# A change to a kernel

A Trainium2 kernel in Tile. Each change is traced through the code before it is run; then its result is given, and at the end why.

## The inputs

From the reference program:

~~~python
D_MODEL = 2048
BATCH = 1
SEQ = 512
DEPTH = 1
DEC_BATCH = 8
DEC_SEQ = 8
PAST_LEN = 512
PAGE_SIZE = 128
RET_HEADS = 4
RET_DK = 256
RET_DV = 256
RET_WIDTH = RET_HEADS * RET_DV
RET_CHUNK = 128
NSA_HEADS = 16
NSA_KV = 4
NSA_REP = NSA_HEADS // NSA_KV
HEAD_DIM = 64
NSA_WIDTH = NSA_HEADS * HEAD_DIM
CMP_LEN = 32
CMP_STRIDE = 16
CMP_HIDDEN = 256
SEL_BLK = 64
SEL_TOPK = 16
WINDOW = 512
WIN_QBLK = 128
SEL_QBLK = 32
SCALE = HEAD_DIM ** -0.5
D_MIX = RET_WIDTH + NSA_WIDTH
SPLITS = (RET_HEADS * RET_DK, RET_HEADS * RET_DK, RET_WIDTH, RET_WIDTH, NSA_WIDTH, 6 * NSA_KV * HEAD_DIM, 3 * NSA_HEADS)
D_IN = sum(SPLITS)
D_FF = 5632
CONV_W = 3
EPS = 1e-6
kernel_name = 'retnet_nsa_hymba_convffn_step'
_drawn_inputs = setup_inputs
def setup_inputs(seed: int = 0) -> dict:
    key = jax.random.key(seed)
    ks = iter(jax.random.split(key, 32))
    def nrm(shape, scale):
        return jax.random.normal(next(ks), shape, jnp.float32) * scale
    n_pages = PAST_LEN // PAGE_SIZE
    n_used = DEC_BATCH * n_pages
    n_pool = n_used + max(1, n_used // 4)
    win_buf = min(WINDOW, PAST_LEN)
    L = DEPTH
    return {
        'x_prompt': nrm((BATCH, SEQ, D_MODEL), 1.0),
        'x_sample': nrm((DEC_BATCH, DEC_SEQ, D_MODEL), 1.0),
        'cache_kv': nrm((L, n_pool, PAGE_SIZE, 4, NSA_KV, HEAD_DIM), 1.0),
        'cache_win': nrm((L, DEC_BATCH, win_buf, 2, NSA_KV, HEAD_DIM), 1.0),
        'state_ret': nrm((L, DEC_BATCH, RET_HEADS, RET_DK, RET_DV), 0.5),
        'state_conv': nrm((L, DEC_BATCH, CONV_W - 1, 2 * D_FF), 1.0),
        'page_table': jax.random.permutation(next(ks), n_pool)[:n_used].reshape(DEC_BATCH, n_pages).astype(jnp.int32),
        'g_attn': 1.0 + nrm((L, D_MODEL), 0.1),
        'w_in': nrm((L, D_MODEL, D_IN), D_MODEL ** -0.5),
        'q_norm': 1.0 + nrm((L, HEAD_DIM), 0.1),
        'k_norm_cmp': 1.0 + nrm((L, HEAD_DIM), 0.1),
        'k_norm_slc': 1.0 + nrm((L, HEAD_DIM), 0.1),
        'k_norm_win': 1.0 + nrm((L, HEAD_DIM), 0.1),
        'cmp_pe': nrm((L, 2, CMP_LEN, HEAD_DIM), 0.5),
        'cmp_w1': nrm((L, 2, CMP_LEN, HEAD_DIM, CMP_HIDDEN), (CMP_LEN * HEAD_DIM) ** -0.5),
        'cmp_b1': nrm((L, 2, CMP_HIDDEN), 0.01),
        'cmp_w2': nrm((L, 2, CMP_HIDDEN, HEAD_DIM), CMP_HIDDEN ** -0.5),
        'cmp_b2': nrm((L, 2, HEAD_DIM), 0.01),
        'ret_gn': 1.0 + nrm((L, RET_HEADS, RET_DV), 0.1),
        'w_out': nrm((L, D_MIX, D_MODEL), D_MIX ** -0.5),
        'g_ffn': 1.0 + nrm((L, D_MODEL), 0.1),
        'w_up': nrm((L, D_MODEL, 2 * D_FF), D_MODEL ** -0.5),
        'conv_w': nrm((L, CONV_W, 2 * D_FF), CONV_W ** -0.5),
        'conv_b': nrm((L, 2 * D_FF), 0.01),
        'w_down': nrm((L, D_FF, D_MODEL), D_FF ** -0.5),
    }
def setup_inputs(seed=0):
    import zlib
    import numpy as np
    out = dict(_drawn_inputs(seed))
    spreads = {}
    factors = {'q_norm': 3.494, 'k_norm_cmp': 8.0, 'cmp_b1': 8.0, 'cmp_b2': 8.0, 'conv_b': 8.0}
    for name, (base, spread) in spreads.items():
        noise = np.random.default_rng([zlib.crc32(name.encode()), seed]).standard_normal(out[name].shape)
        drawn = base * np.exp(spread * noise) if base else spread * noise
        out[name] = __import__('jax').numpy.asarray(drawn.astype(out[name].dtype))
    for name, factor in factors.items():
        out[name] = (out[name] * factor).astype(out[name].dtype)
    return out
~~~

## The kernel

This version passes the check below. Parts that the changes do not touch are left out, as marked.

~~~python
from collections import deque
from contextlib import ExitStack
import numpy as np
import concourse.bass as bass
from concourse import mybir
from concourse.bass import ds
F32 = mybir.dt.float32
F32R = mybir.dt.float32r
I32 = mybir.dt.int32
AF = mybir.ActivationFunctionType
ALU = mybir.AluOpType
AX = mybir.AxisListType
PSUM = bass.MemoryType.PSUM
DRAM = bass.MemoryType.DRAM
NT = 576
NP = 512
HB = 288
D_FF = 5632
EPS = 1e-6
FW = 594
WAIT, NOW = object(), object()
# ... lines 22 to 25 left out
class Stream:
    def __init__(self, k, raw_bufs, ahead):
        self.k = k
        self.raws = {}
        self.raw_order = []
        self.raw_tiles = {}
        self.chunks = []
        self.loaded = 0
        self.prepped = self.split = 0
        self.late = None
        self.used = 0
        self.raw_bufs = raw_bufs
        self.ahead = ahead
        self.parts = {}
        self.last_use = {}
    def add(self, key, ap, shape, sub):
        if key not in self.raws:
            self.raws[key] = (ap, shape)
            self.raw_order.append(key)
# ... lines 45 to 51 stand in the diff
        self.k.nc.sync.dma_start(out=t, in_=ap)
        self.raw_tiles[key] = t
# ... lines 54 to 61 stand in the diff
        lo = self.k.wpool.tile([128, 4, w], F32R, name="wlo", tag="wlo", bufs=self.ahead)
        self.k.nc.scalar.activation(hi, src, AF.Copy)
        self._lo()
        self.late = (hi, lo, src)
        self.parts[self.prepped] = (hi, lo)
        self.prepped += 1
    def _lo(self):
        if self.late:
            hi, lo, src = self.late
            self.k.nc.vector.tensor_tensor(lo, src, hi.bitcast(F32), ALU.subtract)
            self.late = None
# ... lines 73 to 82 stand in the diff
        if j >= self.split:
            self._lo()
        return self.parts.pop(j)
    def prep_to(self, n):
        while self.prepped < min(len(self.chunks), n):
            self._prep()
class Clock:
    def __init__(self):
        self.at = {"pe": 0.0, "dve": 0.0, "act": 0.0, "pool": 0.0, "sync": 0.0}
        self.written, self.read = {}, {}
        self.last = 0.0
    def issue(self, eng, outs, ins, cost, dma=0.0):
# ... lines 95 to 101 left out
        self.at[eng] = t + cost
# ... lines 103 to 111 left out
class Engine:
    def __init__(self, eng, clock, name, cost):
        self._eng, self._clock, self._name, self._cost = eng, clock, name, cost
    def __getattr__(self, f):
# ... lines 116 to 119 left out
        def call(*a, **kw):
            dma = f == "dma_start"
            c = 0.0 if dma else self._cost(f, a, kw)
            outs = [kw["out"] if "out" in kw else a[0]] + [kw[n] for n in ("accum_out",) if n in kw]
# ... lines 124 to 164 left out
        self.gen, self.time, self.last, self.eng, self.done = gen, time, last, "pe", False
class Kern:
# ... lines 167 to 171 left out
        self.threads = []
        self.flags = set()
        self.free = {}
        self.slots = {}
        self.held = set()
    def spawn(self, gen, now=False, first=False):
        k = self.clock
        th = Thread(gen, k.last + 180, k.last)
        self.threads.insert(0, th) if first else self.threads.append(th)
        if now:
            self.step(th)
        return th
    def join(self, *ths):
        while not all(t.done for t in ths):
            yield WAIT
    def step(self, th):
        k = self.clock
        while True:
# ... lines 190 to 214 left out
            else:
                t = k.ready(d) if d != 0 else th.last
# ... lines 217 to 222 left out
    def pump(self):
        k = self.clock.at
        for _ in range(6):
            if max(k["dve"], k["act"]) - k["pe"] > self.backlog:
                return
            for th in list(self.threads):
                if self.runs(th) and self.step(th):
                    break
# ... lines 231 to 244 stand in the diff
            return True
        return False
    def give(self, what):
        self.free[what] += 1
    def act(self, out, in_, func=AF.Copy, **kw):
        return self.nc.scalar.activation(out, in_, func, **kw)
    def sub(self, out, a, b):
        return self.nc.vector.tensor_tensor(out, a, b, ALU.subtract)
    def split(self, hi, lo, src):
        self.act(hi, src)
        self.sub(lo, src, hi.bitcast(F32))
    def split_ps(self, hi, lo, src, p):
        self.held.add(p.tensor.name)
        return self.spawn(self._split(hi, lo, src, p), first=True)
    def split_sb(self, hi, lo, src):
        return self.spawn(self._split(hi, lo, src), first=True)
    def _split(self, hi, lo, src, p=None):
# ... lines 262 to 273 left out
    def tr(self, out, in_):
        k = in_.shape[0]
        self.nc.tensor.transpose(out, in_, self.ident[:k, :k])
    def z(self, name="z"):
        return self.zpool.tile([128, NT], F32, name=name, tag="z")
    def ps(self, tag, shape=(128, 512)):
        t = self.psum.tile(list(shape), F32, name=tag, tag=tag, bufs=PSB[tag])
        self.slots.setdefault(tag, deque(maxlen=PSB[tag])).append(t.tensor.name)
        return t
# ... lines 283 to 289 left out
    def want(self, tag, shape=(128, 512), hold=False):
        yield tag
        while self.slot_free(tag) + 180 > self.clock.at["pe"]:
            yield tag
        t = self.ps(tag, shape)
        if hold:
            self.held.add(t.tensor.name)
        return t
    def done(self, t):
        self.held.discard(t.tensor.name)
    def zp(self):
        free = self.slot_free("zp")
        t = self.ps("zp", (128, 1024))
        self.clock.read[t.tensor.name] = free
        return t
    @staticmethod
    def halves(ps):
        return ps.rearrange("p (a b) -> p a b", a=2)[:, :, :HB]
    @staticmethod
    def h2(t):
# ... lines 310 to 324 stand in the diff
                    last = q == nq - 1 and i == 3
                    for n, (w, x) in enumerate(((hi, ahi), (lo, ahi), (hi, alo))):
                        for h in range(2):
                            self.mm(o[:M, 512 * h:512 * h + HB], w[:, i, :M], x[:, HB * h:HB * h + HB],
                                    first and n == 0, last and n == 2)
                        if n < 2:
                            self.pump()
# ... lines 332 to 338 stand in the diff
        ids = []
        for h in range(len(kts) // 8):
            r = kts[8 * h] * 128
            ap = w[r:r + 1024, c0:c0 + M].rearrange("(k p) c -> p k c", p=128)
            for s in range(2):
                ids.append(self.st.add((key, c0, h), ap, (8, M), lambda t, s=s: t[:, 4 * s:4 * s + 4, :]))
        return ids
    def add_pair(self, w, kts, c0, c1, key):
        ids = ([], [])
        for h in range(len(kts) // 8):
            r = kts[8 * h] * 128
            for s in range(2):
                for n, c in enumerate((c0, c1)):
# ... lines 352 to 373 stand in the diff
        nc.vector.memset(self.half, 0.0)
        for h in range(2):
# ... lines 376 to 437 stand in the diff
        if scale is None:
            self.nc.vector.tensor_tensor(self.h2(z[:M]), self.halves(ps)[:M], r, ALU.mult)
        else:
            self.nc.vector.scalar_tensor_tensor(self.h2(z[:M]), self.halves(ps)[:M], scale, r,
                                                op0=ALU.mult, op1=ALU.mult)
        return z
    def gates_done(self, ps):
        nc = self.nc
# ... lines 446 to 448 left out
        self.gsc = self.dram("gsc", (48, 64))
        nc.gpsimd.dma_start(out=self.gsc, in_=z[:48, NP:NT])
        self.gt = self.ppool.tile([128, 4, 48], F32, name="gt")
        yield "pe", z
        p = yield from self.want("fa", hold=True)
# ... lines 454 to 458 left out
    def norms(self, sq, w, sel, n):
# ... lines 460 to 487 left out
        outs = []
# ... lines 489 to 515 left out
    def kv_done(self, kind, gp, ps):
# ... lines 517 to 570 left out
    def add_post(self, gen):
        self.spawn(gen, now=True, first=True)
    def compress(self):
        nc, a = self.nc, self.a
        kv = a["cache_kv"][0].rearrange("n (p t) k g d -> n p t k (g d)", t=2)
        with ExitStack() as es:
# ... lines 577 to 600 left out
            for c in range(2):
# ... lines 602 to 604 left out
                for q in range(5):
                    if q < 4:
                        raws.append(pool.tile([128, 4, 256], F32, name="w1r", tag="pc", bufs=2))
# ... lines 608 to 613 left out
                for ch in range(3):
# ... lines 615 to 622 left out
                    ths = []
                    for s in range(3):
# ... lines 625 to 631 left out
                        for gp in range(2):
# ... lines 633 to 641 left out
                            else:
                                xr = self.z("xr")
# ... lines 644 to 715 left out
    def put_mix(self, kt, c0, src, w):
        hi, lo = self.zr("mh"), self.zr("ml")
# ... lines 718 to 756 left out
    def att_group(self, pool, st, g, dc, blk):
# ... lines 758 to 760 left out
        def load(kind, n):
            ld = pool.tile([128, 512], F32, name="ld", tag="ld", bufs=2)
            if kind == "v":
                nc.sync.dma_start(out=ld[:, :256].rearrange("p (a b) -> p a b", a=4),
                                  in_=self.vs[n, gp].rearrange("p (a b) -> p a b", a=4)[:, :, hs])
            elif kind == "q":
                for s in range(2):
                    nc.sync.dma_start(out=ld[64 * s:64 * s + 64],
                                      in_=self.qs[2 * g + n // 2][64 * (n % 2):64 * (n % 2) + 64])
            else:
                for s in range(2):
                    nc.sync.dma_start(out=ld[64 * s:64 * s + 64], in_=self.ks[n, gp][hs])
            return ld
# ... lines 774 to 891 left out
        ths = []
# ... lines 893 to 906 left out
        self.spawn(self.att_values(pool, st, g, r, half, spans, P, m, ths), first=True)
# ... lines 908 to 922 left out
        self.act(m, m, scale=-1.0)
# ... lines 924 to 969 left out
            st["mix"] = pool.tile([128, 512], F32, name="mx", tag="mx", bufs=2)
# ... lines 971 to 989 left out
            pool = es.enter_context(self.tc.tile_pool(name="dec", bufs=1, side="right"))
            st = {}
            bias = pool.tile([128, 552 + 520], F32, name="bias")
# ... lines 993 to 1045 left out
    def dec_scores(self, pool, st, b, bias, qf, kn, gd, md):
# ... lines 1047 to 1053 left out
        for br in range(2):
# ... lines 1055 to 1058 left out
            ths = [thq]
# ... lines 1060 to 1088 left out
        self.spawn(self.dec_values(pool, st, b, P, m, late, mr, gd, md), first=True)
    def dec_bias(self, P, p, bias, m, br, hf, w):
# ... lines 1091 to 1093 left out
        add = lambda c0, c1, col: self.nc.vector.tensor_tensor_reduce(
# ... lines 1095 to 1100 left out
    def dec_values(self, pool, st, b, P, m, late, mr, gd, md):
# ... lines 1102 to 1126 left out
        ths = [self.split_ps(pm[0], pm[1], p[:48, :128], p)]
# ... lines 1128 to 1130 left out
        for br in range(2):
# ... lines 1132 to 1135 left out
            c0 = (0, 560)[br]
# ... lines 1137 to 1169 left out
    def ret_done(self, kind, h, half, ps):
        nc = self.nc
        z = self.ev(ps, scale=0.0625 if kind == "k" else None)
        key = (kind, h)
        if half == 0:
            self.rd[key] = self.dram(f"r{kind}{h}", (128, 2 * NT))
        d = self.rd[key]
        if kind in "qk":
            if half == 0:
                self.rx1 = z
                return
            x1 = self.rx1
            yield 0
            t1, t2 = self.z("t1"), self.z("t2")
            tt = nc.vector.tensor_tensor
            tt(t1, x1, self.cos, ALU.mult)
            tt(t2, z, self.sin, ALU.mult)
            tt(t1, t1, t2, ALU.subtract)
            gt = nc.gpsimd.tensor_tensor
            gt(x1, x1, self.sin, ALU.mult)
            gt(z, z, self.cos, ALU.mult)
            gt(z, z, x1, ALU.add)
            nc.gpsimd.dma_start(out=d[:, :NT], in_=t1)
            nc.gpsimd.dma_start(out=d[:, NT:], in_=z)
        else:
            if kind == "g":
                self.act(z, z, AF.Silu)
            nc.gpsimd.dma_start(out=d[:, NT * half:NT * half + NT], in_=z)
        if half == 1:
            self.flags.add(f"r{kind}{h}")
        yield 0
# ... lines 1201 to 1222 left out
    def ret_head(self, pool, h, zeta, bm, xi, dmk, qx):
# ... lines 1224 to 1242 left out
        ths = [self.split_sb(k[0], k[1], kf)]
# ... lines 1244 to 1252 left out
        sm, ths = [], []
        yield "pe", q[1], k[1]
        for j in range(4):
# ... lines 1256 to 1260 left out
            sm.append([pool.tile([128, n], F32R, name=f"s{i}", tag=f"s{i}{j}") for i in range(2)])
# ... lines 1262 to 1312 left out
        of = pool.tile([128, 2, NT], F32, name="of", tag="ld", bufs=3)
# ... lines 1314 to 1362 left out
    def ret_gate(self, pool, h, of):
        while f"rg{h}" not in self.flags:
            yield WAIT
        rg = pool.tile([128, 2, NT], F32, name="rg", tag="ld", bufs=3)
# ... lines 1367 to 1390 left out
    def ret_samples(self, pool, h, S, load_state, kd, sd, vd, bm, qx, of, ths):
# ... lines 1392 to 1422 left out
        ss = pool.tile([64, 1], F32, name="ss", tag="ss")
# ... lines 1424 to 1426 left out
        self.act(ss, ss, AF.Sqrt, scale=1.0 / 256, bias=self.eps[:64])
        yield "dve", ss
        nc.vector.reciprocal(ss, ss)
        nc.vector.tensor_scalar(t, t, ss, None, op0=ALU.mult)
        yield "pe", t
        p = yield from self.want("fa", hold=True)
        for e in range(2):
            self.tr(p[:, 64 * e:64 * e + 64], t[:, 128 * e:128 * e + 128])
        yield "act", p
        self.act(of[:, :, NP:NT], p[:, :128].rearrange("p (e i) -> p e i", e=2))
        self.done(p)
        self.give("samples")
    def ret_state(self, h, b, S, p, load_state):
        sn = self.z("sn")[:, :512]
        yield "dve", p
        self.nc.vector.scalar_tensor_tensor(sn, S[b].rearrange("p a b -> p (a b)"), GAM[h] ** 8, p,
                                            op0=ALU.mult, op1=ALU.add)
        self.done(p)
        self.nc.gpsimd.dma_start(out=self.a["ret_sample"][0, b, h].rearrange("(k p) e -> p k e", p=128),
# ... lines 1446 to 1457 stand in the diff
        nc.vector.tensor_tensor(self.h2(h), self.halves(ps), self.h2(x), ALU.add)
        sq = self.z("sq")
        self.act(sq, h, AF.Square)
        if ot == 0:
# ... lines 1462 to 1470 stand in the diff
        self.acts[kt] = (hi, lo)
    def second_norm(self):
        r = yield from self.norms([self.ssq], NT, self.ones, 2048)
        self.nc.vector.tensor_copy(self.rstd[:, :NP], r[0])
        self.nc.vector.tensor_copy(self.rstd[:, NP:NT], r[1][:, 64:128])
        self.done(r[0])
        self.done(r[1])
    def ffn_consts(self):
        nc, a = self.nc, self.a
        pool = self.fpool
        self.cw = pool.tile([128, 4, 88], F32, name="cw")
        for j in range(4):
# ... lines 1483 to 1486 left out
            p = yield from self.want("f2")
# ... lines 1488 to 1491 left out
        src = a["state_conv"][0].rearrange("b r (f p) -> f (b r) p", p=128)
# ... lines 1493 to 1501 left out
        self.U = [[pool.tile([128, FW], F32, name=f"u{i}{s}") for s in range(2)] for i in range(2)]
        for i in range(2):
            for s in range(2):
                nc.gpsimd.memset(self.U[i][s][:, 0:2], 0.0)
        yield 0
    def conv(self, f, s, ps):
        nc = self.nc
        c = 44 * s + f
        U = self.U[f % 2][s]
        r = self.rstd
        tt = nc.vector.tensor_tensor
        d = U[:, NP + 2:FW].rearrange("p (b i) -> p b i", i=10)
        tt(U[:, 2:2 + HB], ps[:, :HB], r[:, :HB], ALU.mult)
        tt(U[:, 2 + HB:2 + NP], ps[:, 512:512 + NP - HB], r[:, HB:NP], ALU.mult)
        tt(d[:, :, 2:10], ps[:, 512 + NP - HB:512 + HB].rearrange("p (b t) -> p b t", b=8),
           r[:, NP:NT].rearrange("p (b t) -> p b t", b=8), ALU.mult)
        nc.gpsimd.tensor_copy(d[:, :, 0:2], self.prev[:, c].rearrange("p (b r) -> p b r", b=8))
        if f % 7 == 0:
# ... lines 1520 to 1555 stand in the diff
        nc.vector.tensor_tensor(h, self.halves(ps), h, ALU.add)
        if last:
            self.spawn(self.store_y(ot))
    def store_y(self, ot):
        nc, a = self.nc, self.a
        h = self.hT[:, ot]
        yt = self.fpool.tile([128, 4, 128], F32, name="yt", tag="yt", bufs=2)
        yd = self.fpool.tile([64, 128], F32, name="yd", tag="yd", bufs=2)
        p = yield from self.want("fa")
        for t in range(4):
            self.tr(p[:, 128 * t:128 * t + 128], h[:, 128 * t:128 * t + 128])
        self.act(yt, p.rearrange("p (a b) -> p a b", a=4))
        yield 0
        p = yield from self.want("f2")
        self.tr(p[:64, :128], h[:, NP:NT])
# ... lines 1571 to 1575 left out
    def run(self):
        tc, nc, a = self.tc, self.nc, self.a
        with ExitStack() as es:
# ... lines 1579 to 1586 left out
            self.acts = [None] * 16
            self.st = Stream(self, 2, 4)
            w_in, w_out, w_up, w_down = a["w_in"][0], a["w_out"][0], a["w_up"][0], a["w_down"][0]
            K16 = list(range(16))
            plan = []
            for kind in ("k_cmp", "v_cmp"):
                for gp in range(2):
                    plan.append(("kv", kind, gp, 5120 + 256 * KIND[kind] + 128 * gp))
            plan.append(("gates", None, None, 6656))
            for gp in range(2):
                for kind in ("k_slc", "k_win", "v_slc", "v_win"):
                    plan.append(("kv", kind, gp, 5120 + 256 * KIND[kind] + 128 * gp))
                for i in range(4):
                    plan.append(("q", 4 * gp + i, None, 4096 + 512 * gp + 128 * i))
            for h in range(4):
                for kind, c0 in (("q", 0), ("k", 1024), ("v", 2048)):
# ... lines 1603 to 1632 stand in the diff
            self.kdec = pp.tile([128, 2, 2, 64], F32, name="kdec")
            self.kcd = [pp.tile([128, 2, 8, 32], F32R, name=f"kcd{i}") for i in range(2)]
            self.kcp = pp.tile([128, 4, 32], F32, name="kcp")
            self.vcp = pp.tile([128, 4, 64], F32, name="vcp")
# ... lines 1637 to 1648 stand in the diff
                    self.add_post(self.gates_done(ps))
                elif p[0] == "q":
# ... lines 1651 to 1714 stand in the diff
        for ot in range(16):
            acts = [self.gs[4 * c + i] for i in range(4)]
            ps, = self.gemm([([downs[c][ot]], 128, [0, 1, 2, 3], acts)])
            self.down_done(ot, ps, c == 10)
        for i in range(4):
            self.gs.pop(4 * c + i)
    def add_down(self, w, c):
        ids = []
        for o2 in range(8):
            ap = w[512 * c:512 * c + 512, 256 * o2:256 * o2 + 256].rearrange("(k p) c -> p k c", p=128)
            for s in range(2):
                ids.append(self.st.add(("down", c, o2), ap, (4, 256), lambda t, s=s: t[:, :, 128 * s:128 * s + 128]))
        return ids
def constants():
    f = np.float32
    c = {"c_ident": np.eye(128, dtype=f)}
# ... lines 1731 to 1759 left out
    same = (i[:, None] // 8 == i[None] // 8) & (i[None] >= i[:, None])
# ... lines 1761 to 1781 left out
    for name, shape in _OUTS:
# ... lines 1783 to 1787 left out
~~~

## The check

Each version is built for the chip and then run in the instruction-level simulator with its race detector on. The run must end, and the outputs must be finite and agree with the reference within bounds. A version can fail by a data race, a semaphore race, a deadlock, NaN or inf, wrong values, a read of memory that it has not written, or a refusal by the build. The simulator fills memory that was never written with NaN and refuses most reads of bytes that still belong to an earlier tile. Tile gives a tile its slot at its first write; tiles of one tag take their slots in the order in which the code first writes them, while other ready work may be reordered; a deadlock over slots is found when the kernel is built.

## Change 1, to the kernel above

~~~diff
--- before.py
+++ after.py
@@ -45,7 +45,7 @@
         self.chunks.append((key, sub))
         self.last_use[key] = len(self.chunks) - 1
         return len(self.chunks) - 1
-    def _load(self):
+    def load(self):
         key = self.raw_order[self.loaded]
         ap, shape = self.raws[key]
         t = self.k.wpool.tile([128] + list(shape), F32, name="raw", tag="raw", bufs=self.raw_bufs)
@@ -54,8 +54,10 @@
         self.loaded += 1
     def _prep(self):
         key, sub = self.chunks[self.prepped]
+        if key not in self.raw_tiles:
+            self._lo()
         while key not in self.raw_tiles:
-            self._load()
+            self.load()
         src = sub(self.raw_tiles[key])
         w = src.shape[-1]
         hi = self.k.wpool.tile([128, 4, w], F32R, name="whi", tag="whi", bufs=self.ahead)
@@ -73,10 +75,7 @@
             self.split += 1
         done = sum(1 for q in self.raw_order[:self.loaded] if self.last_use[q] < self.split)
         while self.loaded < len(self.raw_order) and self.loaded - done < self.raw_bufs:
-            self._load()
-    def start(self):
-        while self.loaded < min(self.raw_bufs, len(self.raw_order)):
-            self._load()
+            self.load()
     def get(self, j):
         if j >= self.prepped:
             self.prep_to(j + 1)
@@ -231,14 +230,16 @@
             else:
                 return
     backlog = 5000.0
-    def drain(self):
+    def until(self, ok):
         idle = 0
-        while self.threads:
+        while not ok():
             th = min(self.threads, key=lambda t: t.time)
             self.clock.at["pe"] = max(self.clock.at["pe"], th.time)
             idle = 0 if self.step(th) else idle + 1
             if idle > 2000 * (len(self.threads) + 1):
                 raise RuntimeError("threads wait for what never comes")
+    def drain(self):
+        self.until(lambda: not self.threads)
     def take(self, what):
         if self.free[what] > 0:
             self.free[what] -= 1
@@ -310,15 +311,16 @@
         return t.rearrange("p (a b) -> p a b", a=2)
     def dram(self, name, shape):
         return self.dpool.tile(list(shape), F32, name=name)
-    def gemm(self, tiles, on_kt=None):
+    def gemm(self, tiles, on_kt=None, before=None, ahead=None):
         outs = [self.zp() for _ in tiles]
         nq = len(tiles[0][0])
         for q in range(nq):
             parts = [self.st.get(t[0][q]) for t in tiles]
             for i in range(4):
+                if before:
+                    before(tiles[0][2][4 * q + i])
                 for t, o, (hi, lo) in zip(tiles, outs, parts):
-                    kts = t[2]
-                    kt = kts[4 * q + i]
+                    kt = t[2][4 * q + i]
                     ahi, alo = self.acts[kt] if t[3] is None else t[3][kt]
                     M = t[1]
                     first = q == 0 and i == 0
@@ -332,7 +334,7 @@
                 if on_kt:
                     on_kt(tiles[0][2][4 * q + i])
                 if i == 3:
-                    self.st.prep_to(max(t[0][q] for t in tiles) + 1 + self.st.ahead)
+                    self.st.prep_to(max(t[0][q] for t in tiles) + 1 + (ahead or self.st.ahead))
                 self.pump()
         return outs
     def add_tile(self, w, kts, c0, M, key):
@@ -352,22 +354,26 @@
                     ap = w[r:r + 1024, c:c + 128].rearrange("(k p) c -> p k c", p=128)
                     ids[n].append(self.st.add((key, c, h), ap, (8, 128), lambda t, s=s: t[:, 4 * s:4 * s + 4, :]))
         return ids
-    def consts(self):
+    def consts(self, xp):
         nc, a, cp = self.nc, self.a, self.cpool
         self.ident = cp.tile([128, 128], F32, name="ident")
-        nc.scalar.dma_start(out=self.ident, in_=a["c_ident"])
-        rows = self.z("rows")[:82, :128]
+        nc.sync.dma_start(out=self.ident, in_=a["c_ident"])
         v = lambda n, p: a[n].rearrange("l (r c) -> (l r) c", c=p)
-        nc.scalar.dma_start(out=rows[0:16], in_=v("g_attn", 128))
-        nc.scalar.dma_start(out=rows[16:32], in_=v("g_ffn", 128))
-        nc.scalar.dma_start(out=rows[32:40], in_=a["ret_gn"].rearrange("l h (r c) -> (l h r) c", c=128))
-        nc.scalar.dma_start(out=rows[40:44], in_=a["cmp_b1"].rearrange("l c (r p) -> (l c r) p", p=128))
+        ga = xp.tile([16, 128], F32, name="ga")
+        nc.scalar.dma_start(out=ga, in_=v("g_attn", 128))
+        rows = self.rows = xp.tile([66, 128], F32, name="rows")
+        load = nc.gpsimd.dma_start
+        load(out=rows[0:16], in_=v("g_ffn", 128))
+        load(out=rows[16:24], in_=a["ret_gn"].rearrange("l h (r c) -> (l h r) c", c=128))
+        load(out=rows[24:28], in_=a["cmp_b1"].rearrange("l c (r p) -> (l c r) p", p=128))
         for i, n in enumerate(("q_norm", "k_norm_slc", "k_norm_win", "k_norm_cmp")):
             for s in range(2):
-                nc.scalar.dma_start(out=rows[44 + i:45 + i, 64 * s:64 * s + 64], in_=a[n])
+                load(out=rows[28 + i:29 + i, 64 * s:64 * s + 64], in_=a[n])
         for s in range(2):
-            nc.scalar.dma_start(out=rows[48:50, 64 * s:64 * s + 64], in_=a["cmp_b2"].rearrange("l c d -> (l c) d"))
-        nc.scalar.dma_start(out=rows[50:82], in_=a["cmp_pe"].rearrange("l c (k t) d -> (l c k) (t d)", t=2))
+            load(out=rows[32:34, 64 * s:64 * s + 64], in_=a["cmp_b2"].rearrange("l c d -> (l c) d"))
+        load(out=rows[34:66], in_=a["cmp_pe"].rearrange("l c (k t) d -> (l c k) (t d)", t=2))
+        self.page = cp.tile([1, 32], I32, name="page")
+        load(out=self.page, in_=a["page_table"].rearrange("b p -> (b p)").rearrange("(o n) -> o n", o=1))
         self.eps = cp.tile([128, 1], F32, name="eps")
         nc.vector.memset(self.eps, EPS)
         self.half = cp.tile([128, 2], F32, name="half")
@@ -376,62 +382,81 @@
             nc.vector.memset(self.half[64 * h:64 * h + 64, h:h + 1], 1.0)
         self.ones = cp.tile([128, 1], F32, name="ones")
         nc.vector.memset(self.ones, 1.0)
-        self.page = cp.tile([1, 32], I32, name="page")
-        nc.scalar.dma_start(out=self.page, in_=a["page_table"].rearrange("b p -> (b p)").rearrange("(o n) -> o n", o=1))
         self.vec = cp.tile([128, 82], F32, name="vec")
         p = self.ps("f2")
-        self.tr(p[:, :82], rows)
-        nc.vector.tensor_copy(self.vec, p[:, :82])
-        self.qg8 = cp.tile([128, 1], F32, name="qg8")
-        nc.vector.tensor_scalar(self.qg8, self.vec[:, 44:45], 0.125, None, op0=ALU.mult)
+        self.tr(p[:, :16], ga)
+        self.act(self.vec[:, :16], p[:, :16])
+    def more_consts(self):
+        p = self.ps("f2")
+        self.tr(p[:, :66], self.rows)
+        self.act(self.vec[:, 16:82], p[:, :66])
+        self.qg8 = self.cpool.tile([128, 1], F32, name="qg8")
+        self.nc.vector.tensor_scalar(self.qg8, self.vec[:, 44:45], 0.125, None, op0=ALU.mult)
     def root(self, out, in_, n):
         self.act(out, in_, AF.Sqrt, scale=1.0 / n, bias=self.eps[:in_.shape[0]])
         self.nc.vector.reciprocal(out, out)
-    def load_x(self):
+    def x_start(self, xp):
         nc, a = self.nc, self.a
-        self.rstd = self.cpool.tile([128, NT], F32, name="rstd")
-        with self.tc.tile_pool(name="xp", bufs=1, side="right") as xp:
-            xs = []
-            for t in range(5):
-                n = 128 if t < 4 else 64
-                x = xp.tile([128, 2048], F32, name=f"x{t}")
-                src = a["x_prompt"][0, 128 * t:128 * t + 128] if t < 4 else a["x_sample"].rearrange("b t d -> (b t) d")
-                nc.sync.dma_start(out=x[:n], in_=src)
-                xs.append(x)
-            self.st.start()
-            ss = xp.tile([128, 5], F32, name="ss")
-            junk = xp.tile([128, 2048], F32, name="junk")
-            for t in range(5):
-                n = 128 if t < 4 else 64
-                nc.vector.scalar_tensor_tensor(junk[:n], xs[t][:n], 1.0, xs[t][:n], op0=ALU.mult, op1=ALU.mult,
-                                               accum_out=ss[:n, t:t + 1])
-            self.xT = []
-            for kt in range(16):
-                p = self.zp()
-                for t in range(5):
-                    n = 128 if t < 4 else 64
-                    self.tr(p[:, 128 * t:128 * t + n], xs[t][:n, 128 * kt:128 * kt + 128])
-                hi = self.apool.tile([128, NT], F32R, name=f"ah{kt}", tag=f"ah{kt}")
-                lo = self.apool.tile([128, NT], F32R, name=f"al{kt}", tag=f"al{kt}")
-                g = self.vec[:, kt:kt + 1]
-                self.act(hi, p[:, :NT], scale=g)
-                nc.vector.scalar_tensor_tensor(lo, p[:, :NT], g, hi.bitcast(F32), op0=ALU.mult, op1=ALU.subtract)
-                self.acts[kt] = (hi, lo)
-                xt = self.z("xt")
-                if kt % 2:
-                    self.act(xt, p[:, :NT])
-                else:
-                    nc.vector.tensor_copy(xt, p[:, :NT])
-                d = self.dram(f"xT{kt}", (128, NT))
-                nc.gpsimd.dma_start(out=d, in_=xt)
-                self.xT.append(d)
-            self.root(ss[:, 0:4], ss[:, 0:4], 2048)
-            self.root(ss[:64, 4:5], ss[:64, 4:5], 2048)
-            p = self.zp()
-            for t in range(5):
-                n = 128 if t < 4 else 64
-                self.tr(p[:, 128 * t:128 * t + n], ss[:n, t:t + 1].to_broadcast([n, 128]))
-            nc.vector.tensor_copy(self.rstd, p[:, :NT])
+        self.xs, self.xT = [], []
+        for b in range(4):
+            c = slice(512 * b, 512 * b + 512)
+            x = xp.tile([128, 4, 512], F32, name=f"x{b}")
+            d = xp.tile([64, 512], F32, name=f"d{b}")
+            nc.sync.dma_start(out=x, in_=a["x_prompt"][0, :, c].rearrange("(t p) c -> p t c", p=128))
+            nc.sync.dma_start(out=d, in_=a["x_sample"].rearrange("b t d -> (b t) d")[:, c])
+            self.xs.append((x, d))
+            if b < 2:
+                self.st.load()
+        self.ss = xp.tile([128, 4, 4], F32, name="ss")
+        self.ssd = xp.tile([64, 4], F32, name="ssd")
+        self.junk = [xp.tile([128, 512], F32, name=f"junk{i}") for i in range(2)]
+    def x_tile(self, kt):
+        nc = self.nc
+        b, i = kt // 4, kt % 4
+        x, d = self.xs[b]
+        p = self.ps("fa")
+        for t in range(4):
+            self.tr(p[:, 128 * t:128 * t + 128], x[:, t, 128 * i:128 * i + 128])
+        if i == 0:
+            self.px = self.ps("f2")
+            for n in range(4):
+                self.tr(self.px[:, 64 * n:64 * n + 64], d[:, 128 * n:128 * n + 128])
+        pd = self.px[:, 64 * i:64 * i + 64]
+        hi = self.apool.tile([128, NT], F32R, name=f"ah{kt}", tag=f"ah{kt}")
+        lo = self.apool.tile([128, NT], F32R, name=f"al{kt}", tag=f"al{kt}")
+        xt = self.z("xt")
+        g = self.vec[:, kt:kt + 1]
+        for src, c in ((p, slice(0, NP)), (pd, slice(NP, NT))):
+            self.act(hi[:, c], src, scale=g)
+            nc.vector.scalar_tensor_tensor(lo[:, c], src, g, hi.bitcast(F32)[:, c], op0=ALU.mult, op1=ALU.subtract)
+            if kt % 2:
+                self.act(xt[:, c], src)
+            else:
+                nc.vector.tensor_copy(xt[:, c], src)
+        self.acts[kt] = (hi, lo)
+        dst = self.dram(f"xT{kt}", (128, NT))
+        nc.gpsimd.dma_start(out=dst, in_=xt)
+        self.xT.append(dst)
+        for t in ([i] if i < 3 else [3, 4]):
+            src, o = (x[:, t], self.ss[:, t, b:b + 1]) if t < 4 else (d, self.ssd[:, b:b + 1])
+            j = self.junk[t % 2][:src.shape[0]]
+            if t % 2:
+                self.act(j, src, AF.Square, accum_out=o)
+            else:
+                nc.vector.scalar_tensor_tensor(j, src, 1.0, src, op0=ALU.mult, op1=ALU.mult, accum_out=o)
+    def x_norm(self):
+        nc = self.nc
+        r = self.cpool.tile([128, 5], F32, name="xr")
+        nc.vector.tensor_reduce(out=r[:, 0:4], in_=self.ss, axis=AX.X, op=ALU.add)
+        nc.vector.tensor_reduce(out=r[:64, 4:5], in_=self.ssd, axis=AX.X, op=ALU.add)
+        self.root(r[:, 0:4], r[:, 0:4], 2048)
+        self.root(r[:64, 4:5], r[:64, 4:5], 2048)
+        p, pd = self.ps("fa"), self.ps("fa")
+        for t in range(4):
+            self.tr(p[:, 128 * t:128 * t + 128], r[:, t:t + 1].to_broadcast([128, 128]))
+        self.tr(pd[:, :64], r[:64, 4:5].to_broadcast([64, 128]))
+        nc.vector.tensor_copy(self.rstd[:, :NP], p)
+        nc.vector.tensor_copy(self.rstd[:, NP:], pd[:, :64])
     def ev(self, ps, M=128, scale=None):
         z = self.z()
         r = self.h2(self.rstd[:M])
@@ -1446,12 +1471,29 @@
                                  in_=sn.rearrange("p (k e) -> p k e", k=2))
         if b + 2 < 8:
             load_state(b + 2)
-    def load_mix(self, kt):
-        hi = self.apool.tile([128, NT], F32R, name=f"ah{kt}", tag=f"ah{kt}")
-        lo = self.apool.tile([128, NT], F32R, name=f"al{kt}", tag=f"al{kt}")
-        self.nc.sync.dma_start(out=hi.bitcast(F32), in_=self.mixh[kt])
-        self.nc.sync.dma_start(out=lo.bitcast(F32), in_=self.mixl[kt])
-        self.acts[kt] = (hi, lo)
+    def slot(self, k):
+        return [self.apool.tile([128, NT], F32R, name=f"a{n}{k}", tag=f"a{n}{k}") for n in "hl"]
+    def load_mix(self, kt, queue):
+        t = self.slot(kt)
+        for x, d in zip(t, (self.mixh[kt], self.mixl[kt])):
+            queue.dma_start(out=x.bitcast(F32), in_=d)
+        self.mixs[kt] = t
+    def load_heads(self):
+        for h in range(4):
+            while f"mix{h}" not in self.flags:
+                yield WAIT
+            for e in range(2):
+                self.load_mix(2 * h + e, self.nc.gpsimd)
+            yield NOW
+    def xload(self, ot, pool, tags):
+        if ot < 16:
+            x = pool.tile([128, NT], F32, name="xr", tag=tags[ot % 2])
+            self.nc.sync.dma_start(out=x, in_=self.xT[ot])
+            return x
+    def part_done(self, ot, ps, x):
+        h = self.z("hx")
+        self.nc.vector.tensor_tensor(self.h2(h), self.halves(ps), self.h2(x), ALU.add)
+        self.nc.gpsimd.dma_start(out=self.xT[ot], in_=h)
     def out_done(self, ot, ps, x):
         nc = self.nc
         h = self.hT[:, ot]
@@ -1462,9 +1504,8 @@
             nc.vector.tensor_copy(self.ssq, sq)
         else:
             nc.vector.tensor_tensor(self.ssq, self.ssq, sq, ALU.add)
-    def split_h(self, kt):
-        hi = self.apool.tile([128, NT], F32R, name=f"ah{kt}", tag=f"ah{kt}")
-        lo = self.apool.tile([128, NT], F32R, name=f"al{kt}", tag=f"al{kt}")
+    def split_h(self, kt, k):
+        hi, lo = self.slot(k)
         g = self.vec[:, 16 + kt:17 + kt]
         self.act(hi, self.hT[:, kt], scale=g)
         self.nc.vector.scalar_tensor_tensor(lo, self.hT[:, kt], g, hi.bitcast(F32), op0=ALU.mult, op1=ALU.subtract)
@@ -1520,36 +1561,51 @@
             self.cst[s] = self.fpool.tile([128, 18, 7], F32, name="cst", tag=f"cst{s}", bufs=1)
         tail = bass.AP(tensor=U.tensor, offset=U[:, NP:NP + 1].offset, ap=[U.ap[0], [10, 9], [1, 2]])
         nc.gpsimd.tensor_copy(self.cst[s][:, :, f % 7].rearrange("p (k r) -> p k r", r=2), tail)
-        C = self.fpool.tile([128, FW - 2], F32, name="C", tag=f"C{s}", bufs=1)
-        w = self.cw
-        self.act(C, U[:, 2:FW], AF.Identity, scale=w[:, 2, c:c + 1], bias=w[:, 3, c:c + 1])
-        for j in range(2):
-            nc.vector.scalar_tensor_tensor(C, U[:, j:j + FW - 2], w[:, j, c:c + 1], C, op0=ALU.mult, op1=ALU.add)
-        if s == 0:
-            self.act(C, C, AF.Silu)
-        return C
-    def tails(self, f, s):
-        nc, a = self.nc, self.a
-        n = f % 7 + 1
-        p = yield from self.want("f2")
-        self.tr(p[:126, :128], self.cst[s].rearrange("p k j -> p (k j)"))
-        t = self.fpool.tile([126, 128], F32, name="ct", tag="ct", bufs=2)
-        self.act(t, p[:126, :128])
-        f0 = (44 * s + f - n + 1) * 128
-        for k in range(18):
-            dst = a["conv_prompt"][0, 0, k] if k < 2 else a["conv_sample"][0, (k - 2) // 2, k % 2]
-            nc.sync.dma_start(out=dst[f0:f0 + 128 * n].rearrange("(j p) -> j p", p=128), in_=t[7 * k:7 * k + n])
-        yield 0
-    def gate_mul(self, f, A, B):
+    def gated(self, f):
         nc = self.nc
+        w, C = self.cw, []
+        for s in range(2):
+            U, c = self.U[f % 2][s], 44 * s + f
+            t = self.fpool.tile([128, FW - 2], F32, name="C", tag=f"C{s}", bufs=1)
+            yield "act", U
+            self.act(t, U[:, 2:FW], AF.Identity, scale=w[:, 2, c:c + 1], bias=w[:, 3, c:c + 1])
+            yield "dve", t
+            for j in range(2):
+                nc.vector.scalar_tensor_tensor(t, U[:, j:j + FW - 2], w[:, j, c:c + 1], t, op0=ALU.mult, op1=ALU.add)
+            if s == 0:
+                yield "act", t
+                self.act(t, t, AF.Silu)
+            C.append(t)
+        A, B = C
         g = self.z("g")
+        yield "dve", A, B
         nc.vector.tensor_tensor(g[:, :NP], A[:, :NP], B[:, :NP], ALU.mult)
         d = lambda t: bass.AP(tensor=t.tensor, offset=t[:, NP + 2:NP + 3].offset, ap=[t.ap[0], [10, 8], [1, 8]])
         nc.vector.tensor_tensor(g[:, NP:NT].rearrange("p (b t) -> p b t", b=8), d(A), d(B), ALU.mult)
         hi = self.fpool.tile([128, NT], F32R, name="gh", tag="gh", bufs=5)
         lo = self.fpool.tile([128, NT], F32R, name="gl", tag="gl", bufs=5)
-        self.split(hi, lo, g)
+        yield "act", g
+        self.act(hi, g)
+        yield "dve", hi
+        self.sub(lo, g, hi.bitcast(F32))
         self.gs[f] = (hi, lo)
+    def tails(self, f, s):
+        nc, a = self.nc, self.a
+        n = f % 7 + 1
+        yield self.cst[s]
+        p = yield from self.want("f2", hold=True)
+        self.tr(p[:126, :128], self.cst[s].rearrange("p k j -> p (k j)"))
+        t = self.fpool.tile([126, 128], F32, name="ct", tag="ct", bufs=2)
+        yield "act", p
+        self.act(t, p[:126, :128])
+        self.done(p)
+        d = self.dram(f"ct{f}{s}", (126, 128))
+        nc.gpsimd.dma_start(out=d, in_=t)
+        cols = slice((44 * s + f - n + 1) * 128, (44 * s + f + 1) * 128)
+        d = d.rearrange("(k j) p -> k j p", j=7)[:, :n]
+        for rows, dst in ((slice(0, 2), a["conv_prompt"][0, 0]),
+                          (slice(2, 18), a["conv_sample"][0].rearrange("b r c -> (b r) c"))):
+            nc.gpsimd.dma_start(out=dst[:, cols].rearrange("k (j p) -> k j p", p=128), in_=d[rows])
     def down_done(self, ot, ps, last):
         nc = self.nc
         h = self.h2(self.hT[:, ot])
@@ -1603,30 +1659,39 @@
                     for half in range(2):
                         plan.append(("ret", kind, (h, half), c0 + 256 * h + 128 * half))
             rg = [("ret", "g", (h, half), 3072 + 256 * h + 128 * half) for h in range(4) for half in range(2)]
-            plan += rg[:6]
+            plan += rg
             jobs = [(p, self.add_tile(w_in, K16, p[3], 48 if p[0] == "gates" else 128, "in")) for p in plan]
-            last_in = (rg[6:], self.add_pair(w_in, K16, rg[6][3], rg[7][3], "in"))
-            KO = list(range(8, 16)) + list(range(8))
             n_up = 44
-            outs = [self.add_pair(w_out, KO, 0, 128, "out")]
-            outs += [self.add_tile(w_out, KO, 128 * o, 128, "out") for o in range(2, 14)]
-            outs.append(self.add_pair(w_out, KO, 14 * 128, 15 * 128, "out"))
-            KU = K16
+            outs = [[self.add_tile(w_out, list(range(k, k + 8)), 128 * o, 128, "out") for o in range(16)]
+                    for k in (8, 0)]
             ups, downs = [], []
             for f in range(44):
-                ups.append([self.add_tile(w_up, KU, c, 128, "up") for c in (128 * f, D_FF + 128 * f)])
+                ups.append([self.add_tile(w_up, K16, c, 128, "up") for c in (128 * f, D_FF + 128 * f)])
                 if f % 4 == 0 and f:
                     downs.append(self.add_down(w_down, f // 4 - 1))
             downs.append(self.add_down(w_down, 10))
-            self.consts()
-            self.load_x()
-            self.st.prep_to(4)
+            self.rstd = self.cpool.tile([128, NT], F32, name="rstd")
+            with tc.tile_pool(name="xp", bufs=1, side="right") as xp:
+                self.consts(xp)
+                self.x_start(xp)
+                self.x_tile(0)
+                self.st.prep_to(1)
+                self.x_tile(1)
+                def before(kt):
+                    if kt + 2 < 16:
+                        self.x_tile(kt + 2)
+                    if kt % 4 == 1:
+                        self.st.prep_to(kt // 4 + 2)
+                p, ids = jobs.pop(0)
+                ps, = self.gemm([(ids, 128, K16, None)], before=before, ahead=1)
+                self.x_norm()
+                self.more_consts()
             mid = es.enter_context(ExitStack())
             self.ppool = mid.enter_context(tc.tile_pool(name="nsa", bufs=1, side="right"))
             pp = self.ppool
             self.spool = pp
-            self.cos = pp.tile([128, NT], F32, name="cos")
-            self.sin = pp.tile([128, NT], F32, name="sin")
+            self.cos = pp.tile([128, NT], F32, name="cos", tag="cos")
+            self.sin = pp.tile([128, NT], F32, name="sin", tag="sin")
             nc.sync.dma_start(out=self.cos, in_=a["c_cos"])
             nc.sync.dma_start(out=self.sin, in_=a["c_sin"])
             self.qdec = pp.tile([128, 8, 64], F32, name="qdec")
@@ -1637,12 +1702,16 @@
             self.qs, self.ks, self.vs, self.vdec, self.xcs, self.rd = {}, {}, {}, {}, {}, {}
             self.mixh = [self.dram(f"mixh{k}", (128, NT)) for k in range(16)]
             self.mixl = [self.dram(f"mixl{k}", (128, NT)) for k in range(16)]
-            for b in range(8):
-                nc.gpsimd.dma_start(out=a["win_sample"].rearrange("l b t k g d -> (l b) t (k g d)")[b, 0:504],
-                                    in_=a["cache_win"][0, b, 8:512].rearrange("t k g d -> t (k g d)"))
+            self.add_post(self.kv_done(p[1], p[2], ps))
             self.spawn(self.background())
-            for p, ids in jobs:
-                ps, = self.gemm([(ids, 48 if p[0] == "gates" else 128, K16, None)])
+            self.mixs = {}
+            for n, (p, ids) in enumerate(jobs):
+                last = n == len(jobs) - 1
+                if last:
+                    self.until(lambda: "dec" in self.flags)
+                    self.spawn(self.load_heads())
+                ps, = self.gemm([(ids, 48 if p[0] == "gates" else 128, K16, None)],
+                                on_kt=(lambda kt: kt < 8 or self.load_mix(kt, nc.sync)) if last else None)
                 if p[0] == "kv":
                     self.add_post(self.kv_done(p[1], p[2], ps))
                 elif p[0] == "gates":
@@ -1651,64 +1720,64 @@
                     self.add_post(self.q_done(p[1], ps))
                 else:
                     self.add_post(self.ret_done(p[1], *p[2], ps))
-            ps = self.gemm([(ids, 128, K16, None) for ids in last_in[1]])
-            for p, o in zip(last_in[0], ps):
-                self.add_post(self.ret_done(p[1], *p[2], o))
-            self.drain()
             if self.stop == "mix":
+                self.drain()
                 for k in range(16):
                     for n, d in (("mixh", self.mixh), ("mixl", self.mixl)):
                         nc.sync.dma_start(out=self.dbg[n][k], in_=d[k])
                 return
+            x = [self.xload(ot, pp, ("cos", "sin")) for ot in range(2)]
+            for ot in range(16):
+                ps, = self.gemm([(outs[0][ot], 128, list(range(8, 16)), self.mixs)])
+                self.part_done(ot, ps, x.pop(0))
+                x.append(self.xload(ot + 2, pp, ("cos", "sin")))
+            self.drain()
             mid.close()
-            for kt in KO:
-                self.load_mix(kt)
-            self.finish(es, outs, ups, downs, KO)
+            self.finish(es, outs[1], ups, downs)
     def background(self):
         yield from self.compress()
         yield from self.attend()
         yield from self.decode()
         yield from self.retention()
-    def finish(self, es, outs, ups, downs, KO):
+    def finish(self, es, outs, ups, downs):
         tc, nc, a = self.tc, self.nc, self.a
         self.fpool = es.enter_context(tc.tile_pool(name="ffn", bufs=1, side="right"))
         self.hT = self.fpool.tile([128, 16, NT], F32, name="hT")
-        self.ssq = self.z("ssq")
+        self.ssq = self.fpool.tile([128, NT], F32, name="ssq", tag="C0", bufs=1)
         self.spawn(self.ffn_consts())
         self.cst = [None, None]
-        def xload(ot):
-            x = self.z("xr")
-            nc.sync.dma_start(out=x, in_=self.xT[ot])
-            return x
-        x0, x1 = xload(0), xload(1)
-        ps = self.gemm([(ids, 128, KO, None) for ids in outs[0]])
-        self.out_done(0, ps[0], x0)
-        self.out_done(1, ps[1], x1)
-        for ot in range(2, 14):
-            x = xload(ot)
-            ps, = self.gemm([(outs[ot - 1], 128, KO, None)])
-            self.out_done(ot, ps, x)
-        self.drain()
-        x0, x1 = xload(14), xload(15)
-        ps = self.gemm([(ids, 128, KO, None) for ids in outs[13]])
-        for kt in range(14):
-            self.split_h(kt)
-        self.out_done(14, ps[0], x0)
-        self.out_done(15, ps[1], x1)
-        self.split_h(14)
-        self.split_h(15)
-        self.spawn(self.second_norm())
+        x = [self.xload(ot, self.fpool, ("x0", "C1")) for ot in range(2)]
+        K16 = list(range(16))
+        for ot in range(16):
+            free = (lambda kt: kt < 7 and self.split_h(kt + 8, kt)) if ot == 15 else None
+            ps, = self.gemm([(outs[ot], 128, K16[:8], self.mixs)], on_kt=free)
+            self.out_done(ot, ps, x.pop(0))
+            x.append(self.xload(ot + 2, self.fpool, ("x0", "C1")))
+            if ot < 8:
+                self.split_h(ot, ot + 8)
+        self.split_h(15, 7)
+        norm = self.spawn(self.second_norm(), first=True)
         self.gs = {}
-        self.drain()
-        K16 = list(range(16))
+        win = a["win_sample"].rearrange("l b t k g d -> (l b) t (k g d)")
+        rest, ths = None, []
         for f in range(44):
-            C = [self.conv(f, s, self.gemm([(ups[f][s], 128, K16, None)])[0]) for s in range(2)]
-            self.gate_mul(f, *C)
+            for s in range(2):
+                ps, = self.gemm([(ups[f][s], 128, K16, None)])
+                if f == 0 and s == 0:
+                    self.until(lambda: norm.done and not self.threads)
+                self.conv(f, s, ps)
+            self.until(lambda: rest is None or rest.done)
+            rest = self.spawn(self.gated(f), first=True)
             if f % 7 == 6 or f == 43:
                 for s in range(2):
                     self.spawn(self.tails(f, s))
+            if 2 <= f < 18:
+                b, t = (f - 2) // 2, 252 * (f % 2)
+                nc.gpsimd.dma_start(out=win[b, t:t + 252],
+                                    in_=a["cache_win"][0, b, 8 + t:260 + t].rearrange("t k g d -> t (k g d)"))
             if f % 4 == 0 and f:
                 self.down(f // 4 - 1, downs)
+        self.until(lambda: rest.done)
         self.down(10, downs)
         self.drain()
     def down(self, c, downs):
~~~

### Trace

1. Hunks in order.
 - `Stream`: `_load` becomes `load`, `start` goes, and `_prep` calls `_lo` before a forced load. Tags `raw` (2 slots), `whi` and `wlo` (4 each).
 - `drain` becomes `until(ok)`.
 - `gemm` gains `before` and `ahead`.
 - `consts(xp)` puts `ga` and `rows` in their own tiles, fills `vec` in two steps, and moves DMAs between queues.
 - `load_x` is split into `x_start`, `x_tile` and `x_norm`. PSUM tags `fa` and `f2`; apool tags `ah{kt}` and `al{kt}`.
 - `load_mix` takes a queue. `slot`, `load_heads`, `xload` and `part_done` are new. `split_h` takes a slot number.
 - `gate_mul` becomes the thread `gated`; `tails` goes through DRAM.
 - `run`: plan takes all of `rg`; `outs` is split into k = 8 and k = 0; the first job runs inside `xp`; w_out's first half runs before `mid.close()`.
 - `finish` uses the second half, and the win copies move into the FFN loop.

2. `vec` columns. Old rows were 0:16 g_attn, 16:32 g_ffn, 32:40 ret_gn, 40:44 b1, 44:48 norms, 48:50 b2, 50:82 pe. The new `rows` tile starts at g_ffn, so its offsets 0, 16, 24, 28, 32, 34 plus 16 give 16, 32, 40, 44, 48, 50. The widths sum to 66. `vec[:, :16]` is written before `x_tile(0)` reads `vec[:, 0:1]`, and `qg8` reads column 44 after `more_consts` writes it. The columns match.

3. First gemm. `x_tile(0)` and `x_tile(1)` run first; at kt = 0 `before` runs `x_tile(2)`, at 13 `x_tile(15)`, at 14 nothing. Each `acts[kt]` is set two trips before its matmul. `px` is rewritten at i = 0 of each block, after the previous block's i = 3 reads. `ss` gets columns b = 0..3 for t = 0..3, the last at kt = 15 (t = 3 and the sample part); `x_norm` comes after. ACT and VectorE may both read PSUM, and Tile orders same-bank pairs. Nothing is left unwritten here.

4. Weight slots in that gemm. `x_start` loads raw 0 and raw 1. Chunks 0 and 1 use raw 0; 2 and 3 use raw 1. Preparing chunk 2 emits `_lo` for chunk 1, so `split` = 2, `done` = 1, and `loaded - done` = 1 < 2 loads raw 2 into raw 0's slot after raw 0's last reader. The forced load's extra `_lo` flushes the late subtract in the same sense. The order is sound provided that each raw's readers are adjacent chunks.

5. Is that proviso kept by the new plan? Job count: 4 + 1 + 2 × (4 + 4) = 21, then 24 q/k/v and 8 gates, total 53. Each has 4 chunks and 2 raws, so jobs own chunks 0..211 and raws 0..105. The "in" keys are `("in", c0, h)` with distinct c0, so these hold.

6. The w_out plan: `outs = [[self.add_tile(w_out, list(range(k, k + 8)), 128 * o, 128, "out") for o in range(16)] for k in (8, 0)]`. In `add_tile`, `for h in range(len(kts) // 8)` has one trip with 8 entries, so h = 0. The key is `(key, c0, h)`.
 - k = 8, o = 0: r = 1024, key ("out", 0, 0), raw 106, chunks 212 and 213.
 - k = 8, o = 15: key ("out", 1920, 0), raw 121, chunks 242 and 243.
 - k = 0, o = 0: r = 0, key ("out", 0, 0) again, chunks 244 and 245.
 `r` is not in the key.

7. Does `add` tell the two apart? `if key not in self.raws:` is false on the second call, so the row 0..1023 access pattern is discarded and no raw is appended. `self.chunks.append((key, sub))` still appends, and `self.last_use[key]` moves to 245. For o = 1 it moves from 215 to 247. The old code passed 16 k-tiles in `KO`, giving h = 0 and 1 with distinct keys; the collision belongs to the split.

8. Running the stream over it. Raws 106 and 107 load as raws 104 and 105 finish. Preparing chunk 214 emits `_lo` for 213, so `split` = 214. Raw 106 has `last_use` 245, which is not below 214, so `done` = 106 and `loaded` = 108: the automatic load stops. Chunk 216 has key ("out", 256, 0), absent from `raw_tiles`. `_prep` flushes `_lo`, then `while key not in self.raw_tiles: self.load()` makes a third `raw` tile regardless of the count. The tag has `bufs=2`, so this tile needs raw 106's slot.

9. Is raw 106's tile finished with? Chunks 244 and 245 take `src = sub(self.raw_tiles[key])` with the same key, and nothing printed removes or replaces the entry. Their ACT copy and VectorE subtract read raw 106's tile much later in the program. The tile's release depends on all its accessors, so the slot stays taken until the reads for chunk 245. The DMA of raw 108 needs that slot.

10. Can the reads for 244 run ahead? ACT's copy for chunk 244 writes a `whi` slot from a tag of 4, first written in code order. That slot comes after the `whi` tiles of 216..243, each freed only by its matmuls. Chunk 216's `whi` comes from raw 108, which waits for the slot. So raw 108 waits for 244/245, 244 waits for the slot order through 216, and 216 waits for raw 108. This is a cycle on every schedule. Were the slots plentiful, the second half would still multiply rows 1024..2047 into heads 0..7, which is wrong values, but the build meets the cycle first.

11. Remaining places, briefly. `load_mix` for kt ≥ 8 comes in `on_kt`, after the last matmul on that `acts[kt]`, under the same tags `ah{k}`/`al{k}`. `load_heads` rests on the flags `mix{h}` and `dec`, set in unprinted lines. `split_h(ot, ot + 8)` for ot < 8 takes slots 8..15, whose mix tiles were last read before `mid.close()`. `split_h(kt + 8, kt)` for kt 0..6 follows that kt's last matmul; `split_h(15, 7)` follows the gemm. `xload` writes `cos`/`sin` slots, and `x0`/`C1` afterwards, with two live at a time.

12. `gated` and `conv`: `U[f % 2]` alternates, and `until(rest.done)` comes before the next `gated`, so C0, C1 and U are not overtaken. In `tails` each DRAM tile is read on the queue that wrote it; queue order does not order a read after the write here, and Tile's tracking of the tile supplies the wait.

13. Weighing: the shared "out" key makes three live tiles contend for two `raw` slots, with the release of the oldest behind work that needs the third. It is independent of schedule and met during building, before any value could be compared. The expected outcome is a slot deadlock.

Verdict before the run: it deadlocks (chance of passing: 4 in 100).

### Result

The version deadlocked.

~~~text
DeadlockException: Deadlock detected!
Tile raw_15219 (needed by I-15220, InstDMACopy from kernel.py::129) is waiting for a slot of tag 'raw' (without tag= or offset=, a tile's tag is its name) of pool 'w' (bufs=2); all of that tag's slots are held by raw_14884, raw_15001.
If the tiles on a line above must be live at the same time, raise bufs= for their tag or give some of them another tag.
  line 1853, in kernel: with _tile.TileContext(nc) as tc:
~~~

## Trying a fix

Steps 6 to 10 found this. Likely raw_14884 and raw_15001 are raws 106 and 107, and raw_15219, at I-15220, is the forced raw 108 under bufs=2. The key needs the row offset; `add_pair` omits it too, so both are mended.

~~~diff
--- before.py
+++ after.py
@@ -344,5 +344,5 @@
             ap = w[r:r + 1024, c0:c0 + M].rearrange("(k p) c -> p k c", p=128)
             for s in range(2):
-                ids.append(self.st.add((key, c0, h), ap, (8, M), lambda t, s=s: t[:, 4 * s:4 * s + 4, :]))
+                ids.append(self.st.add((key, c0, r), ap, (8, M), lambda t, s=s: t[:, 4 * s:4 * s + 4, :]))
         return ids
     def add_pair(self, w, kts, c0, c1, key):
@@ -353,5 +353,5 @@
                 for n, c in enumerate((c0, c1)):
                     ap = w[r:r + 1024, c:c + 128].rearrange("(k p) c -> p k c", p=128)
-                    ids[n].append(self.st.add((key, c, h), ap, (8, 128), lambda t, s=s: t[:, 4 * s:4 * s + 4, :]))
+                    ids[n].append(self.st.add((key, c, r), ap, (8, 128), lambda t, s=s: t[:, 4 * s:4 * s + 4, :]))
         return ids
     def consts(self, xp):
~~~

The halves of `w_out` get r = 1024 and r = 0, so 32 distinct raws, each read by two adjacent chunks. At chunk 214, `split` is 214, `done` 107 and `loaded` 108, so raw 108 follows raw 106's last reader. Tile sizes stay the same. What remains is what the deadlock hid: the mix slots, the `C0` and `C1` reuse, and `tails` reading `self.cst[s]` after a wait. These look sound in the printed lines, so a pass is likelier than not. Chance of passing: 77 in 100.

The patched version passed the check.

The run confirms that distinct keys for the two halves remove the deadlock; it was not run on a chip. The patch cures the fault and gives up no part of the change. The `add_pair` hunk is unproven, since no printed line calls it now. The try called `tails` sound, but by the printed lines it reads `self.cst[s]` again after its wait, where a later `conv` may have replaced it. The outputs agree with the reference, so this build did not meet that. Passing the tile to `tails` at the spawn would mend it; binding it inside would not be enough, because `spawn` without `now` runs none of the generator's body.

## Why change 1 failed

The rule comes from the code and the message together: a `raw` tile keeps its slot until its last reader, and a forced load ignores the count of slots still in use. A cache key must therefore hold everything that tells two loads apart. Before the change the w_out calls passed 16 k-tiles each, so h was 0 and 1 and stood in for the row offset.

On a chip. The build stops while the instructions are being ordered, so no program exists and nothing reaches a chip.

The trace in hindsight. The forecast was right, by the true cause. Steps 6 to 9 decided it, and step 5's counts of 53 jobs, 212 chunks and 106 raws hold. By the message any free slot of the tag would have served raw 108; raw 107's is held as well, until the reads for chunk 247.

Step 10 has two false phrases. "each freed only by its matmuls": a `whi` tile is also read by `tensor_tensor(lo, src, hi.bitcast(F32), ALU.subtract)`; the cycle stands. "into heads 0..7": these are k-tiles 0..7, four heads, by `self.load_mix(2 * h + e, self.nc.gpsimd)`. Step 3's "Each `acts[kt]` is set two trips before" misses 0 and 1, set before the loop. Step 4's "Preparing chunk 2 emits `_lo` for chunk 1" is false: in the first gemm chunk 2 is prepared only at kt = 5, and `get(1)` has already emitted that `_lo` by `if j >= self.split:`; `split` = 2, `done` = 1 and the load of raw 2 stand.

Step 10's wrong values were not run; the patched version agrees with the reference. Step 11 rested on left-out flag lines. The pass bears out steps 11 and 12 for the simulator.

To carry over. When a change splits one cached load plan into several calls, check that the cache key still holds everything that tells the loads apart, here the row offset, and recompute the last use that holds each slot.
